# Opening phase rework: first RMSNorm with the gain applied as rows, normalised activations transposed and split one token block at a time, and the first input-projection chunks split in halves

A Trainium2 kernel in raw Bass, reviewed for correctness before it was run.

## The reference

~~~python
import jax, jax.numpy as jnp
from jax import lax
import numpy as np
D_MODEL = 1024
BATCH = 1
SEQ = 512
DEPTH = 1
HEAD_DIM = 64
A_Q_HEADS = 8
A_KV_HEADS = 2
B_Q_HEADS = 8
B_KV_HEADS = 2
A_Q = A_Q_HEADS * HEAD_DIM
A_KV = A_KV_HEADS * HEAD_DIM
B_Q = B_Q_HEADS * HEAD_DIM
B_KV = B_KV_HEADS * HEAD_DIM
IN_COLS = A_Q + 2 * A_KV + B_Q + 2 * B_KV + 2 * D_MODEL
Q_BLOCK = 128
WINDOW = 128
GRID_W = 64
ROPE_THETA = 10000.0
N_EXPERTS = 32
TOP_K = 4
D_FF = 1024
SWIGLU_LIMIT = 7.0
SWIGLU_ALPHA = 1.702
MOE_BLOCK = 128
EPS = 1e-6
NEG_INF = -1e30
kernel_name = "hybrid_gated_gqa_window_sink_moe_encoder"
def rmsnorm(x, g):
    xf = x.astype(jnp.float32)
    y = xf * lax.rsqrt(jnp.mean(xf * xf, axis=-1, keepdims=True) + EPS)
    return (y * g.astype(jnp.float32)).astype(x.dtype)
def rope_rotate(x, cos, sin):
    half = x.shape[-1] // 2
    xf = x.astype(jnp.float32)
    x1, x2 = xf[..., :half], xf[..., half:]
    c = cos[:, None, :]
    s = sin[:, None, :]
    return jnp.concatenate([x1 * c - x2 * s, x2 * c + x1 * s], axis=-1).astype(x.dtype)
def rope_1d_tables(seq):
    pos = jnp.arange(seq, dtype=jnp.float32)
    inv = ROPE_THETA ** (-jnp.arange(0, HEAD_DIM, 2, dtype=jnp.float32) / HEAD_DIM)
    ang = pos[:, None] * inv[None, :]
    return jnp.cos(ang), jnp.sin(ang)
def rope_axial_tables(seq):
    rows = seq // GRID_W
    row = jnp.broadcast_to(jnp.arange(rows, dtype=jnp.float32)[:, None], (rows, GRID_W)).reshape(-1)
    col = jnp.broadcast_to(jnp.arange(GRID_W, dtype=jnp.float32)[None, :], (rows, GRID_W)).reshape(-1)
    axis_dim = HEAD_DIM // 2
    inv = ROPE_THETA ** (-jnp.arange(0, axis_dim, 2, dtype=jnp.float32) / axis_dim)
    ang = jnp.concatenate([row[:, None] * inv[None, :], col[:, None] * inv[None, :]], axis=-1)
    return jnp.cos(ang), jnp.sin(ang)
def global_axial_gqa(q, k, v, q_gain, k_gain, cos, sin):
    bsz, seq = q.shape[0], q.shape[1]
    q = rope_rotate(rmsnorm(q, q_gain), cos, sin)
    k = rope_rotate(rmsnorm(k, k_gain), cos, sin)
    groups = A_Q_HEADS // A_KV_HEADS
    nb = seq // Q_BLOCK
    scale = HEAD_DIM ** -0.5
    qb = q.reshape(bsz, nb, Q_BLOCK, A_KV_HEADS, groups, HEAD_DIM).transpose(1, 0, 2, 3, 4, 5)
    def one_block(qblk):
        s = jnp.einsum('bqkgd,bskd->bkgqs', qblk, k, preferred_element_type=jnp.float32) * scale
        p = jax.nn.softmax(s, axis=-1).astype(v.dtype)
        return jnp.einsum('bkgqs,bskd->bqkgd', p, v)
    o = lax.map(one_block, qb)
    return o.transpose(1, 0, 2, 3, 4, 5).reshape(bsz, seq, A_Q)
def window_sink_gqa(q, k, v, sink, cos, sin):
    bsz, seq = q.shape[0], q.shape[1]
    q = rope_rotate(q, cos, sin)
    k = rope_rotate(k, cos, sin)
    groups = B_Q_HEADS // B_KV_HEADS
    nb = seq // Q_BLOCK
    span = Q_BLOCK + 2 * WINDOW
    scale = HEAD_DIM ** -0.5
    qb = q.reshape(bsz, nb, Q_BLOCK, B_KV_HEADS, groups, HEAD_DIM)
    pad = ((0, 0), (WINDOW, WINDOW), (0, 0), (0, 0))
    kpad = jnp.pad(k, pad)
    vpad = jnp.pad(v, pad)
    kidx = jnp.arange(nb)[:, None] * Q_BLOCK + jnp.arange(span)[None, :]
    kwin = kpad[:, kidx]
    vwin = vpad[:, kidx]
    n = jnp.arange(nb)[:, None, None]
    qpos = n * Q_BLOCK + jnp.arange(Q_BLOCK)[None, :, None]
    kpos = n * Q_BLOCK - WINDOW + jnp.arange(span)[None, None, :]
    mask = (jnp.abs(kpos - qpos) <= WINDOW) & (kpos >= 0) & (kpos < seq)
    s = jnp.einsum('bnqkgd,bnjkd->bnkgqj', qb, kwin, preferred_element_type=jnp.float32) * scale
    s = jnp.where(mask[None, :, None, None], s, NEG_INF)
    sink_logit = jnp.broadcast_to(
        sink.astype(jnp.float32).reshape(1, 1, B_KV_HEADS, groups, 1, 1), s.shape[:-1] + (1,))
    p = jax.nn.softmax(jnp.concatenate([s, sink_logit], axis=-1), axis=-1)[..., :-1]
    o = jnp.einsum('bnkgqj,bnjkd->bnqkgd', p.astype(v.dtype), vwin)
    return o.reshape(bsz, seq, B_Q)
def clamped_swiglu(gu):
    gate, up = gu[..., :D_FF], gu[..., D_FF:]
    gate = jnp.minimum(gate, SWIGLU_LIMIT)
    up = jnp.clip(up, -SWIGLU_LIMIT, SWIGLU_LIMIT)
    return (up + 1.0) * (gate * jax.nn.sigmoid(SWIGLU_ALPHA * gate))
def moe(h, w_router, b_router, w_gate_up, b_gate_up, w_down, b_down):
    bsz, seq, d = h.shape
    T = bsz * seq
    hf = h.reshape(T, d)
    logits = jnp.einsum('td,de->te', hf, w_router, preferred_element_type=jnp.float32) \
        + b_router.astype(jnp.float32)
    top_vals, top_idx = lax.top_k(logits, TOP_K)
    gate = jax.nn.softmax(top_vals, axis=-1)
    A = T * TOP_K
    e_flat = top_idx.reshape(A)
    tok_flat = jnp.arange(A, dtype=jnp.int32) // TOP_K
    g_flat = gate.reshape(A)
    order = jnp.argsort(e_flat, stable=True)
    e_sorted = e_flat[order]
    counts = jnp.bincount(e_flat, length=N_EXPERTS)
    padded = (counts + MOE_BLOCK - 1) // MOE_BLOCK * MOE_BLOCK
    ends_p = jnp.cumsum(padded)
    starts_p = ends_p - padded
    starts = jnp.cumsum(counts) - counts
    rank = jnp.arange(A, dtype=jnp.int32) - starts[e_sorted]
    dest = starts_p[e_sorted] + rank
    n_blocks = -(-A // MOE_BLOCK) + N_EXPERTS
    R = n_blocks * MOE_BLOCK
    row_tok = jnp.full((R,), T, jnp.int32).at[dest].set(tok_flat[order])
    row_gate = jnp.zeros((R,), jnp.float32).at[dest].set(g_flat[order])
    block_exp = jnp.minimum(
        jnp.searchsorted(ends_p, jnp.arange(n_blocks) * MOE_BLOCK, side='right'), N_EXPERTS - 1)
    h_pad = jnp.concatenate([hf, jnp.zeros((1, d), hf.dtype)], axis=0)
    xs = h_pad[row_tok].reshape(n_blocks, MOE_BLOCK, d)
    def run_block(args):
        xb, e = args
        gu = xb @ w_gate_up[e] + b_gate_up[e]
        return clamped_swiglu(gu) @ w_down[e] + b_down[e]
    ys = lax.map(run_block, (xs, block_exp)).reshape(R, d)
    ys = ys.astype(jnp.float32) * row_gate[:, None]
    out = jax.ops.segment_sum(ys, row_tok, num_segments=T + 1)[:T]
    return out.astype(h.dtype).reshape(bsz, seq, d)
def setup_inputs(seed: int = 0) -> dict:
    key = jax.random.key(seed)
    ks = jax.random.split(key, 20)
    f32 = jnp.float32
    nrm = lambda k, shape: jax.random.normal(k, shape, dtype=f32)
    L, D, E, F = DEPTH, D_MODEL, N_EXPERTS, D_FF
    return {
        "x": nrm(ks[0], (BATCH, SEQ, D)),
        "g_mix": 1.0 + 0.02 * nrm(ks[1], (L, D)),
        "w_in": nrm(ks[2], (L, D, IN_COLS)) * D ** -0.5,
        "qa_norm": 1.0 + 0.02 * nrm(ks[3], (L, HEAD_DIM)),
        "ka_norm": 1.0 + 0.02 * nrm(ks[4], (L, HEAD_DIM)),
        "sink_b": 0.5 * nrm(ks[5], (L, B_Q_HEADS)),
        "w_branch_a": nrm(ks[6], (L, A_Q, D)) * A_Q ** -0.5,
        "w_branch_b": nrm(ks[7], (L, B_Q, D)) * B_Q ** -0.5,
        "w_out": nrm(ks[8], (L, D, D)) * D ** -0.5,
        "g_ffn": 1.0 + 0.02 * nrm(ks[9], (L, D)),
        "w_router": nrm(ks[10], (L, D, E)) * D ** -0.5,
        "b_router": 0.01 * nrm(ks[11], (L, E)),
        "w_gate_up": nrm(ks[12], (L, E, D, 2 * F)) * D ** -0.5,
        "b_gate_up": 0.01 * nrm(ks[13], (L, E, 2 * F)),
        "w_down": nrm(ks[14], (L, E, F, D)) * F ** -0.5,
        "b_down": 0.01 * nrm(ks[15], (L, E, D)),
        "g_final": 1.0 + 0.02 * nrm(ks[16], (D,)),
    }
def reference(x, g_mix, w_in, qa_norm, ka_norm, sink_b, w_branch_a, w_branch_b, w_out,
              g_ffn, w_router, b_router, w_gate_up, b_gate_up, w_down, b_down, g_final):
    bsz, seq, _ = x.shape
    cos_ax, sin_ax = rope_axial_tables(seq)
    cos_1d, sin_1d = rope_1d_tables(seq)
    splits = np.cumsum([A_Q, A_KV, A_KV, B_Q, B_KV, B_KV, D_MODEL]).tolist()
    for l in range(DEPTH):
        h = rmsnorm(x, g_mix[l])
        proj = h @ w_in[l]
        qa, ka, va, qb, kb, vb, gate_a, gate_b = jnp.split(proj, splits, axis=-1)
        qa = qa.reshape(bsz, seq, A_Q_HEADS, HEAD_DIM)
        ka = ka.reshape(bsz, seq, A_KV_HEADS, HEAD_DIM)
        va = va.reshape(bsz, seq, A_KV_HEADS, HEAD_DIM)
        qb = qb.reshape(bsz, seq, B_Q_HEADS, HEAD_DIM)
        kb = kb.reshape(bsz, seq, B_KV_HEADS, HEAD_DIM)
        vb = vb.reshape(bsz, seq, B_KV_HEADS, HEAD_DIM)
        oa = global_axial_gqa(qa, ka, va, qa_norm[l], ka_norm[l], cos_ax, sin_ax)
        ob = window_sink_gqa(qb, kb, vb, sink_b[l], cos_1d, sin_1d)
        merged = jax.nn.sigmoid(gate_a) * (oa @ w_branch_a[l]) \
            + jax.nn.sigmoid(gate_b) * (ob @ w_branch_b[l])
        x = x + merged @ w_out[l]
        h2 = rmsnorm(x, g_ffn[l])
        x = x + moe(h2, w_router[l], b_router[l], w_gate_up[l], b_gate_up[l], w_down[l], b_down[l])
    return rmsnorm(x, g_final)
_drawn_inputs = setup_inputs
def setup_inputs(seed=0):
    import zlib
    import numpy as np
    out = dict(_drawn_inputs(seed))
    spreads = {}
    factors = {'g_mix': 3.598,
     'qa_norm': 6.707,
     'ka_norm': 8.0,
     'sink_b': 64.0,
     'b_gate_up': 28.463,
     'b_down': 33.095,
     'g_final': 8.153,
     'g_ffn': 3.299,
     'b_router': 4.682}
    for name, (base, spread) in spreads.items():
        noise = np.random.default_rng([zlib.crc32(name.encode()), seed]).standard_normal(out[name].shape)
        drawn = base * np.exp(spread * noise) if base else spread * noise
        out[name] = __import__('jax').numpy.asarray(drawn.astype(out[name].dtype))
    for name, factor in factors.items():
        out[name] = (out[name] * factor).astype(out[name].dtype)
    return out
~~~

## The kernel before

This version passed the check below.

Parts that the change does not touch are left out, as marked.

~~~python
import numpy as np
import concourse.bass as bass
from concourse import mybir
from contextlib import ExitStack
SEQ, D, HD = 512, 1024, 64
NT, KD = SEQ // 128, D // 128
E, FF, TOPK = 32, 1024, 4
CAP = 128
PASSES = -(-SEQ // CAP)
EPS = 1e-6
SLOT = 2048
NIN, NIN_SPLIT = 4, 3
NCH, NHI = 12, 6
SILU_TOP = 7.0 / (1.0 + float(np.exp(-1.702 * 7.0)))
def encoder_block(nc, x, g_mix, w_in, qa_norm, ka_norm, sink_b, w_branch_a, w_branch_b, w_out, g_ffn, w_router,
                  b_router, w_gate_up, b_gate_up, w_down, b_down, g_final, rope, h2buf, acc, bias_parts, out):
    F32, BF16, I32, F32R = mybir.dt.float32, mybir.dt.bfloat16, mybir.dt.int32, mybir.dt.float32r
    ALU, ACT, AX = mybir.AluOpType, mybir.ActivationFunctionType, mybir.AxisListType
    NEG = -1e30
    ROWS = SEQ + CAP
    JOBS = 16
    SCALE = HD ** -0.5
    ctx = ExitStack()
    with ctx:
        def sb(name, shape, dt=F32):
            return ctx.enter_context(nc.sbuf_tensor(name, shape, dt))
        def sem(name):
            return ctx.enter_context(nc.semaphore(name))
        ARENA = (nc.sbuf_usable_end - 196 * 1024) // 32 * 32
        def at(name, kib, shape, dt=F32):
            return nc.alloc_sbuf_tensor_at(name, shape, dt, offset=ARENA + int(kib * 1024))
        raw = at("raw", 0, [128, NIN, SLOT])
        gT = at("gates_T", 32, [128, 16, SEQ])
        zeros = at("zeros", 32, [CAP, D])
        split = at("split", 64, [128, NIN_SPLIT, 2, SLOT], F32R)
        g16 = at("g16", 96, [16, 128])
        wr = at("w_router", 98, [128, KD, E])
        gffn = at("g_ffn_rows", 100, [128, D])
        hT = at("hT", 112, [128, 2, KD, SEQ], F32R)
        xs = at("xs", 144, [128, NT, D])
        xn = at("xn", 160, [128, NT, D])
        qk = at("qk", 144, [128, NT, 20, 2, HD])
        probs = at("probs", 0, [128, 2, 4, 512])
        v_sb = at("v", 184, [128, NT, 256])
        pvs, moved = at("pvs", 184, [128, 2, SEQ]), at("moved", 86, [128, SEQ])
# ... lines 46 to 62 left out
        WO_RAW, WO_HI = (16, 24, 188, 32), (104, 88, 112, 40)
# ... lines 64 to 72 left out
        CH_AT = (48, 56, 0, 8, 16, 24, 32, 40, 80, 88, 112, 120)
        chunk = [at(f"chunk{c}", CH_AT[c], [128, SLOT]) for c in range(NCH)]
        chunk_lo = [at(f"chunk_lo{c}", CH_AT[c], [128, SLOT], F32R) for c in range(NCH)]
        HI_AT = (64, 72, 176, 160, 168, 128)
        chunk_hi = [at(f"chunk_hi{h}", HI_AT[h], [128, SLOT], F32R) for h in range(NHI)]
        XT = at("XT", 96, [128, 2, KD, CAP], F32R)
# ... lines 79 to 110 left out
        SHARED = nc.sbuf_base
        shared = sb("shared", [128, 512])
        band_r = nc.alloc_sbuf_tensor_at("band_r", [128, 3 * 128], F32R, offset=SHARED)
        ident_r = nc.alloc_sbuf_tensor_at("ident_r", [128, 128], F32R, offset=SHARED + 3 * 128 * 4)
        rp = shared[:, :].rearrange("p (c t n) -> p c t n", t=4, n=32)
        posx = shared[:, 0:128].rearrange("p (c e) -> p c e", e=E)
        ex = shared[:, 128:256].rearrange("p (c e) -> p c e", e=E)
        onehot = shared[:, 256:512].bitcast(BF16).rearrange("p (c n) -> p c n", n=CAP)
        gains = sb("gains", [128, 2, HD])
        sink = sb("sink", [128, 8])
        brt = sb("brt", [128, E])
        gcol = sb("gcol", [128, KD])
        eps = sb("eps", [128, 1])
        warm = sb("warm", [128, 1])
        ss = sb("ss", [128, NT])
        rstd = sb("rstd", [128, NT])
        hs = sb("hs", [128, NT, 10])
        negm = sb("negm", [128, 2, 4])
        psum_p = sb("psum_p", [128, 2, 4])
        rinv = sb("rinv", [128, 4, 4])
        lg = sb("lg", [128, NT, E])
# ... lines 132 to 148 left out
        ps = ctx.enter_context(nc.psum_tensor("ps", [128, 8, 512], F32))
        idx_ps = ps[0:CAP, 5, 448:453]
        ADDED = 3 * 16
# ... lines 152 to 163 left out
        ex_used = sem("ex_used")
        pool_step = sem("pool_step")
        eps_set = sem("eps_set")
        ident_set = sem("ident_set")
        pool_past = sem("pool_past")
        zero_set = sem("zero_set")
        pool_consts = sem("pool_consts")
        part_mod_set = sem("part_mod_set")
        pick_set = sem("pick_set")
        gcol_ps = sem("gcol_ps")
        gcol_ready = sem("gcol_ready")
        sq_done = sem("sq_done")
        rt_done = sem("rt_done")
        dve_step = sem("dve_step")
        xn_ready = sem("xn_ready")
        hT_ps = sem("hT_ps")
        hT_hi = sem("hT_hi")
        hT_lo = sem("hT_lo")
        proj_ps = sem("proj_ps")
        proj_out = sem("proj_out")
# ... lines 184 to 277 left out
        out_dve = sem("out_dve")
        scaled = sem("scaled")
        out_pool = sem("out_pool")
        out_stored = sem("out_stored")
        def kp(ap):
            return ap.rearrange("(k p) n -> p k n", p=128)
        IN_CHUNKS, CHUNKS = 14, 18
        chunk_src = [kp(w_in[0, s * 512:(s + 1) * 512, g * 512:(g + 1) * 512]) for g in range(7) for s in range(2)]
        chunk_src += [kp(w[0, :, h * 512:(h + 1) * 512]) for h in range(2) for w in (w_branch_a, w_branch_b)]
        def blocks(t, width):
            return t.rearrange("p (k n) -> p k n", n=width)
        def expert_src(e, c):
            q = c % 4
            if c < 8:
                w = w_gate_up[0, e, q * 256:(q + 1) * 256, (c // 4) * FF:(c // 4 + 1) * FF]
            else:
                w = w_down[0, e, q * 256:(q + 1) * 256, :]
            return w.rearrange("(k p) n -> p k n", k=2)
        def load_expert(sp, c, e):
            sp.dma_start(chunk[c][:, :].rearrange("p (k n) -> p k n", k=2), expert_src(e, c)).then_inc(expert_in[c], 16)
# ... lines 298 to 305 left out
        ENDS = (0, 1, 3, 2)
# ... lines 307 to 311 left out
        TILES = JOBS * NT
# ... lines 313 to 321 left out
        def turned(s):
# ... lines 323 to 326 left out
            if s % 8 == 2 and 18 <= s < 74 or s == 70:
                return "r", 7 if s == 70 else (s - 18) // 8
            return None
        STEPS = TILES + 9
        OUT_BANK = (6, 7, 4, 5)
        turns = [("k", 0), ("q", 0)] + [turned(s) for s in range(STEPS) if turned(s)]
        turn = {u: n for n, u in enumerate(turns)}
        block = ctx.enter_context(nc.Block())
        @block.sync
        def _(sp):
            x_v = x.rearrange("b (c p) n -> (b c) p n", p=128)
            for c in range(NT):
                sp.dma_start(xs[:, c, :], x_v[c]).then_inc(x_in[c], 16)
            def load_chunk(n):
                w = chunk_src[n]
                sp.dma_start(blocks(raw[:, n % NIN, :], w.shape[2]), w).then_inc(chunk_in[n % NIN], 16)
            for n in range(CHUNKS - 2):
                if n >= NIN:
                    sp.wait_ge(in_lo, n - NIN + 1)
                load_chunk(n)
            sp.wait_ge(turn_ps, turn["q", JOBS - 1] + 1)
            for c in range(NT):
                sp.dma_start(xs[:, c, :], x_v[c]).then_inc(xs_back, 16)
            sp.wait_ge(pT_ps, TILES)
            load_chunk(CHUNKS - 2)
            load_chunk(CHUNKS - 1)
            def load_wo(j):
                sp.dma_start(blocks(wo[j][:, :], D), kp(w_out[0, j * 256:(j + 1) * 256, :])).then_inc(wo_in[j], 16)
# ... lines 355 to 411 left out
        def _(pool):
            g = nc.gpsimd
            g.memset(eps[:, :], EPS).then_inc(eps_set, 1)
            g.memset(ident[:, :], 0.0).then_inc(pool_step, 1)
            pool.wait_ge(pool_step, 1)
            g.affine_select(out=ident[:, :], in_=ident[:, :], compare_op=ALU.not_equal, fill=1.0, base=0,
# ... lines 418 to 472 left out
            for c in range(NT):
# ... lines 474 to 479 left out
                g.tensor_tensor(q[:, :, :, 0, :], q[:, :, :, 0, :], q[:, :, :, 1, :],
                                ALU.subtract).then_inc(qk_split, 1)
            def join(j):
                pool.wait_ge(pv_out, j + 1)
# ... lines 484 to 495 left out
            def oT_rest(p):
# ... lines 497 to 499 left out
                g.tensor_tensor(lo[:, p % 4, :], o[:, p % 4, :], hi[:, p % 4, :].bitcast(F32),
                                ALU.subtract).then_inc(oT_lo, 1)
            def spread(p):
                pool.wait_ge(rinv_ready, 2 * p + 2)
# ... lines 504 to 507 left out
                g.tensor_copy(rinv_wide, rinv[:, two:two + 2, :].rearrange("p m n -> p n m").unsqueeze(3)
                              .to_broadcast([128, NT, 2, 64])).then_inc(wide_set, 1)
            pool.wait_ge(v_hi, 2)
            g.tensor_tensor(v_st[:, :, 2:4, 64:128], v_sb[:, :, 128:256].rearrange("p c (g n) -> p c g n", n=HD),
                            v_st[:, :, 2:4, 0:64].bitcast(F32), ALU.subtract).then_inc(v_lo_b, 1)
            for j in range(JOBS - 1):
                if j % 2 == 0:
                    spread(j // 2)
                join(j)
                if j == 0:
                    pool.wait_ge(br_hi_done, 2)
                    pool.wait_ge(joined, 1)
                    g.tensor_tensor(br_lo[:, 3, :], raw[:, 3, :], br_hi[3][:, :].bitcast(F32),
                                    ALU.subtract).then_inc(br_lo_done, 1)
                if j >= 2 and j % 2 == 0:
                    oT_rest(j // 2 - 1)
# ... lines 524 to 546 left out
            def scatter(n, u):
# ... lines 548 to 550 left out
                g.indirect_dma_start(out=acc, out_offset=bass.IndirectOffsetOnAxis(ap=idx[:, u:u + 1], axis=0),
                                     in_=ysb, in_offset=None, compute_op=ALU.add).then_inc(scattered, 16)
            with pool.Fori(0, lead, 4) as i4:
                for u in range(4):
# ... lines 555 to 562 left out
            pool.wait_ge(gfin_in, 16)
            first = fin[:, ENDS[0], :]
            pool.wait_ge(inv_ready, 1)
            g.tensor_scalar(first, first, rstd[:, ENDS[0]:ENDS[0] + 1], None, ALU.mult).then_inc(scaled, 1)
            pool.wait_ge(scaled, 1)
            g.tensor_tensor(first, first, gfin, ALU.mult).then_inc(out_pool, 1)
        @block.scalar
        def _(act):
            a = nc.scalar
            act.dma_start(g16[0:8, :], g_mix.rearrange("l (k p) -> (l k) p", p=128)).then_inc(g_mix_in, 16)
            act.wait_ge(eps_set, 1)
            a.activation(warm[:, :], eps[:, :], ACT.Sqrt)
            for c in range(NT):
                act.wait_ge(x_in[c], 16)
                a.activation(xn[:, c, :], xs[:, c, :], ACT.Square, accum_out=ss[:, c:c + 1]).then_inc(sq_done, 1)
                act.wait_ge(sq_done, c + 1)
                a.activation(ss[:, c:c + 1], ss[:, c:c + 1], ACT.Sqrt, bias=eps[:, 0:1],
                             scale=1.0 / D).then_inc(rt_done, 1)
            act.dma_start(rp, rope.rearrange("(c p) t n -> p c t n", p=128)).then_inc(consts_in, 16)
            act.dma_start(gains[:, 0, :], qa_norm[0:1, :].to_broadcast([128, HD])).then_inc(consts_in, 16)
            act.dma_start(gains[:, 1, :], ka_norm[0:1, :].to_broadcast([128, HD])).then_inc(consts_in, 16)
            act.dma_start(sink[:, :], sink_b[0:1, :].to_broadcast([128, 8])).then_inc(consts_in, 16)
            act.dma_start(brt[:, :], b_router[0:1, :].to_broadcast([128, E])).then_inc(consts_in, 16)
            def in_split_hi(n):
                if n >= IN_CHUNKS:
                    return
                act.wait_ge(chunk_in[n % NIN], 16 * (n // NIN + 1))
                m = n - NIN_SPLIT
                if m >= 0 and m % 2 == 0:
                    act.wait_ge(in_used, m // 2 + 1)
                elif m >= 0:
                    act.wait_ge(proj_ps, 4 * (m // 2) + 4)
                a.activation(split[:, n % NIN_SPLIT, 0, :], raw[:, n % NIN, :], ACT.Copy).then_inc(in_hi, 1)
            in_split_hi(0)
            act.wait_ge(gcol_ready, 1)
            for k in range(KD):
                act.wait_ge(hT_ps, k + 1)
                a.activation(hT[:, 0, k, :], ps[:, k, :], ACT.Copy, scale=gcol[:, k:k + 1]).then_inc(hT_hi, 1)
                if k % 4 == 3:
                    in_split_hi(1 + k // 4)
            def project_out(n):
                grp, c = n // NT, n % NT
                act.wait_ge(proj_ps, n + 1)
                src = ps[:, n % 4 if grp < 6 else 4 + n % 4, :]
                if grp >= 3:
                    a.activation(gT[:, n - 12, :], src, ACT.Sigmoid if grp < 6 else ACT.Copy).then_inc(proj_out, 1)
                    return
                if grp == 0:
                    a.activation(qk[:, c, 0:8, 0, :], src.rearrange("p (h n) -> p h n", n=HD),
                                 ACT.Copy).then_inc(proj_out, 1)
                    return
# ... lines 614 to 620 left out
            def head_root(c):
                act.wait_ge(hs_ready, c + 1)
                a.activation(hs[:, c, :], hs[:, c, :], ACT.Sqrt, bias=eps[:, 0:1],
                             scale=1.0 / HD).then_inc(hrt_done, 1)
            def qk_round(c):
                act.wait_ge(rope_done, c + 1)
# ... lines 627 to 631 left out
            def branch_hi(n):
                m = n % NIN
                act.wait_ge(chunk_in[m], 16 * (n // NIN + 1))
                a.activation(br_hi[m][:, :], raw[:, m, :], ACT.Copy).then_inc(br_hi_done, 1)
            def exps(i):
                j, n = divmod(i, NT)
# ... lines 638 to 653 left out
                if j == 0:
                    act.wait_ge(v_lo, 1)
                    act.wait_ge(v_lo_b, 1)
                a.activation(pvs[:, j % 2, :], ps[:, 6 + j % 2, :], ACT.Copy).then_inc(pv_out, 1)
            def oT_round(p):
                act.wait_ge(turn_out, turn["r", p] + 1)
                o, hi = (oTa, oTa_hi) if p < 4 else (oTb, oTb_hi)
                a.activation(hi[:, p % 4, :], o[:, p % 4, :], ACT.Copy).then_inc(oT_hi, 1)
            act.wait_ge(xn_ready, NT)
            act.wait_ge(hT_ps, KD)
            for grp in range(6):
                if grp == 1:
                    act.wait_ge(pool_consts, 1)
                    a.activation(ones_r[:, :], onesb[:, :], ACT.Copy).then_inc(attn_consts, 1)
                    act.wait_ge(consts_in, 80)
                    a.activation(sink_r[:, 0, :], sink[:, :], ACT.Copy).then_inc(sink_top, 1)
                if grp == 3:
                    act.wait_ge(scattered, ADDED)
                if grp:
# ... lines 673 to 688 left out
                if grp == 2:
                    head_root(1)
            a.activation(warm[:, :], eps[:, :], ACT.Exp)
            branch_hi(IN_CHUNKS)
            a.activation(ident_r[:, :], ident[:, :], ACT.Copy).then_inc(attn_consts, 1)
            a.activation(band_r[:, :], band[:, :], ACT.Copy).then_inc(attn_consts, 1)
            project_out(24)
            k_round(0)
            project_out(25)
            act.wait_ge(in_lo, IN_CHUNKS)
            for i in range(3):
                exps(i)
            project_out(26)
            exps(3)
            project_out(27)
            def v_round(m):
                a.activation(v_st[:, :, 2 * m:2 * m + 2, 0:64],
                             v_sb[:, :, 128 * m:128 * m + 128].rearrange("p c (g n) -> p c g n", n=HD),
                             ACT.Copy).then_inc(v_hi, 1)
            v_round(0)
            for s in range(6, STEPS):
# ... lines 710 to 723 left out
                if s == 66:
                    act.dma_start(wr[:, :, :], kp(w_router[0])).then_inc(late_in, 16)
                    act.dma_start(gffn[:, :], g_ffn[0:1, :].to_broadcast([128, D])).then_inc(late_in, 16)
            oT_round(7)
            a.activation(gT[:, 12:16, :], gT[:, 12:16, :], ACT.Sigmoid).then_inc(gates_late, 1)
# ... lines 729 to 756 left out
            def root(c):
                act.wait_ge(x1_ready, 2 * c + 2)
                act.dma_start(act_v[c], xs[:, c, :]).then_inc(rows_stored, 16)
                a.activation(xn2[c], xs[:, c, :], ACT.Square, accum_out=ss[:, c:c + 1]).then_inc(sq2_done, 1)
                act.wait_ge(sq2_done, c + 1)
                a.activation(ss[:, c:c + 1], ss[:, c:c + 1], ACT.Sqrt, bias=eps[:, 0:1],
                             scale=1.0 / D).then_inc(rt2_done, 1)
            def store_rows(c):
                act.wait_ge(xn2_ready, c + 1)
# ... lines 766 to 791 left out
            def index(n, col):
# ... lines 793 to 795 left out
                a.activation(s1[:, :], f5[:, 1:2], ACT.Identity, bias=idle_row[0:CAP, 0:1],
                             scale=idle_neg[0:CAP, 0:1]).then_inc(part_ready, 1)
                a.activation(s2[:, :], f5[:, 2:3], ACT.Identity, bias=f5[:, 3:4]).then_inc(part_ready, 1)
                act.wait_ge(part_ready, 2 * n + 1)
                a.activation(idx[:, col], f5[:, 0:1], ACT.Identity, bias=s1[:, 0:1]).then_inc(idx_ready, 1)
                act.wait_ge(part_ready, 2 * n + 2)
                a.activation(gates[:, col], f5[:, 4:5], ACT.Identity, bias=s2[:, 0:1]).then_inc(gates_set, 1)
            def rows_hi(n, half):
                act.wait_ge(xt_ps, n)
                a.activation(XT[:, 0, 4 * half:4 * half + 4, :].rearrange("p k n -> p (k n)"),
                             ps[:, 6 + half, 0:4 * CAP], ACT.Copy).then_inc(xt_hi, 1)
            def hidden_hi(n):
                act.wait_ge(hidT_ps, n)
# ... lines 809 to 826 left out
            def sigmoid(used):
                act.wait_ge(ex_used, used)
                a.activation(sg, ps[0:CAP, 0:2, :].rearrange("p t n -> p (t n)"), ACT.Sigmoid,
                             scale=1.702).then_inc(sig_done, 1)
            a.activation(warm[:, :], eps[:, :], ACT.Sigmoid)
            sigmoid(6)
# ... lines 833 to 835 left out
            def rows_out(i, used):
# ... lines 837 to 841 left out
                a.activation(ysb, ps[0:CAP, 4:6, :].rearrange("p t n -> p (t n)"), ACT.Copy,
                             scale=gate_c[:, 0:1]).then_inc(y_ready, 1)
            def act_item(i, nxt, before=True):
                if nxt:
# ... lines 846 to 878 left out
            act_item(last_item, False)
            act.dma_start(gfin, g_final.rearrange("(l n) -> l n", l=1).to_broadcast([128, D])).then_inc(gfin_in, 16)
            act.wait_ge(gates_set, last_item + 1)
            a.activation(gate_c[:, :], gates[:, 3:4], ACT.Copy).then_inc(gate_ready, 1)
            act.wait_ge(ex_used, order(last_item, 11, False) + 3)
            act.wait_ge(gate_ready, last_item + 1)
            for t in range(2):
                a.activation(y_hi[:, t * 512:(t + 1) * 512], ps[0:CAP, 4 + t, :], ACT.Copy,
                             scale=gate_c[:, 0:1]).then_inc(y_top, 1)
            a.activation(warm[:, :], eps[:, :], ACT.Sqrt)
            for n, c in enumerate(ENDS):
                act.wait_ge(sums_ready, n + 1)
                a.activation(fin_sq[:, c, :], fin[:, c, :], ACT.Square, accum_out=ss[:, c:c + 1]).then_inc(fsq_done, 1)
                act.wait_ge(fsq_done, n + 1)
                a.activation(ss[:, c:c + 1], ss[:, c:c + 1], ACT.Sqrt, bias=eps[:, 0:1],
                             scale=1.0 / D).then_inc(frt_done, 1)
        @block.vector
        def _(dve):
            v = nc.vector
            steps = [0]
            def link(ins):
                steps[0] += 1
                ins.then_inc(dve_step, 1)
                dve.wait_ge(dve_step, steps[0])
            for c in range(NT):
                dve.wait_ge(rt_done, c + 1)
                link(v.reciprocal(rstd[:, c:c + 1], ss[:, c:c + 1]))
                v.tensor_scalar(xn[:, c, :], xs[:, c, :], rstd[:, c:c + 1], None, ALU.mult).then_inc(xn_ready, 1)
                if c == 0:
                    dve.wait_ge(gcol_ps, 1)
                    v.tensor_copy(gcol[:, :], ps[:, 7, 0:KD]).then_inc(gcol_ready, 1)
            dve.wait_ge(gcol_ready, 1)
            def in_split_lo(n):
                if n >= IN_CHUNKS:
                    return
                dve.wait_ge(in_hi, n + 1)
                v.tensor_tensor(split[:, n % NIN_SPLIT, 1, :], raw[:, n % NIN, :],
                                split[:, n % NIN_SPLIT, 0, :].bitcast(F32), ALU.subtract).then_inc(in_lo, 1)
            in_split_lo(0)
            for k in range(KD):
                dve.wait_ge(hT_hi, k + 1)
                v.scalar_tensor_tensor(out=hT[:, 1, k, :], in0=ps[:, k, :], scalar=gcol[:, k:k + 1],
                                       in1=hT[:, 0, k, :].bitcast(F32), op0=ALU.mult,
                                       op1=ALU.subtract).then_inc(hT_lo, 1)
                if k % 4 == 3:
                    in_split_lo(1 + k // 4)
            for n in range(NIN_SPLIT, 7):
                in_split_lo(n)
            dve.wait_ge(consts_in, 80)
            dve.wait_ge(sink_top, 1)
            link(v.tensor_tensor(sink_r[:, 1, :], sink[:, :], sink_r[:, 0, :].bitcast(F32), ALU.subtract))
            top, rest = (sink_r[:, m, :].bitcast(F32).unsqueeze(2).to_broadcast([128, 8, 2]) for m in range(2))
            link(v.tensor_scalar(sink_2[:, :, :], top, ident[:, 0:1], None, ALU.mult))
            v.scalar_tensor_tensor(out=sink_2[:, :, :], in0=rest, scalar=ident[:, 1:2],
                                   in1=sink_2[:, :, :].bitcast(F32), op0=ALU.mult, op1=ALU.add).then_inc(attn_consts, 1)
            for c in range(NT):
                dve.wait_ge(proj_out, 8 + c + 1)
# ... lines 936 to 968 left out
            def branch_lo(n):
                m = n % NIN
                dve.wait_ge(br_hi_done, n - IN_CHUNKS + 1)
                v.tensor_tensor(br_lo[:, m, :], raw[:, m, :], br_hi[m][:, :].bitcast(F32),
                                ALU.subtract).then_inc(br_lo_done, 1)
            def k_rest(g):
                dve.wait_ge(k_top, g + 1)
                v.tensor_tensor(k_lo[g % 2][:, :], ps[:, 3, :], k_hi[g % 2][:, :].bitcast(F32),
                                ALU.subtract).then_inc(turn_out, 1)
            def q_out(j):
                dve.wait_ge(turn_ps, turn["q", j] + 1)
                v.tensor_scalar(q_st[j % 4][:, :], ps[:, 3, :], SCALE, None, ALU.mult).then_inc(turn_out, 1)
            def scale_out(p):
                dve.wait_ge(turn_ps, turn["r", p] + 1)
# ... lines 983 to 987 left out
                o = (oTa if p < 4 else oTb)[:, p % 4, :]
                v.tensor_tensor(o, o, ps[:, 3, :], ALU.mult).then_inc(turn_out, 1)
            def pT_remain(i):
                j, kb = tile(i)
                lo, hi = span(j, kb)
                dve.wait_ge(pT_top, i + 1)
                v.tensor_tensor(pT_lo[:, kb, lo:hi], ps[:, 4 + i % 2, lo:hi], pT_hi[:, kb, lo:hi].bitcast(F32),
                                ALU.subtract).then_inc(pT_rest, 1)
            def row_max(i):
                j, n = divmod(i, NT)
# ... lines 998 to 1000 left out
            def inverse(j):
                dve.wait_ge(exps_done, 4 * j + 4)
                v.reciprocal(rinv[:, j % 4, :], psum_p[:, j % 2, :]).then_inc(rinv_ready, 1)
            branch_lo(IN_CHUNKS)
            k_rest(0)
            q_out(0)
            for s in range(1, STEPS):
# ... lines 1008 to 1014 left out
                if s == 6:
                    dve.wait_ge(v_hi, 1)
                    v.tensor_tensor(v_st[:, :, 0:2, 64:128],
                                    v_sb[:, :, 0:128].rearrange("p c (g n) -> p c g n", n=HD),
                                    v_st[:, :, 0:2, 0:64].bitcast(F32), ALU.subtract).then_inc(v_lo, 1)
                if 0 <= s - 7 < TILES:
                    pT_remain(s - 7)
# ... lines 1022 to 1029 left out
            v.tensor_tensor(oTb_lo[:, 3, :], oTb[:, 3, :], oTb_hi[:, 3, :].bitcast(F32),
                            ALU.subtract).then_inc(oT_last, 1)
            def merge_lo(c):
                dve.wait_ge(mT_hi_done, c + 1)
                v.tensor_tensor(mT_lo[:, c, :], mT[:, c, :], mT_hi[c].bitcast(F32),
                                ALU.subtract).then_inc(mT_lo_done, 1)
            def wo_split_lo(j):
                dve.wait_ge(wo_hi_done, j + 1)
                v.tensor_tensor(wo_lo[j][:, :], wo[j][:, :], wo_hi[j][:, :].bitcast(F32),
                                ALU.subtract).then_inc(wo_lo_done, 1)
            for c in range(KD):
                dve.wait_ge(branch_ps, c + 1)
# ... lines 1042 to 1056 left out
            def residual(n):
# ... lines 1058 to 1061 left out
                half = xs[:, c, t * 512:(t + 1) * 512]
                v.tensor_tensor(half, half, ps[:, OUT_BANK[n % 4], :], ALU.add).then_inc(x1_ready, 1)
            def norm(c):
                dve.wait_ge(rt2_done, c + 1)
# ... lines 1066 to 1068 left out
                v.scalar_tensor_tensor(out=xn2[c], in0=xs[:, c, :], scalar=rstd[:, c:c + 1], in1=gffn[:, :],
                                       op0=ALU.mult, op1=ALU.mult).then_inc(xn2_ready, 1)
            def h2_out(c):
                dve.wait_ge(h2T_ps, c + 1)
# ... lines 1073 to 1076 left out
            def choose(c):
# ... lines 1078 to 1081 left out
                link(v.max(m8[:, :], lg[:, c, :]))
                v.tensor_scalar(negl[:, c:c + 1], m8[:, 0:1], -1.0, None, ALU.mult).then_inc(lg_ready, 1)
                link(v.tensor_copy(m8x[:, 0:TOPK], m8[:, 0:TOPK]))
                link(v.match_replace(out=repl[:, :], in_to_replace=m8x[:, :], in_values=lg[:, c, :],
                                     imm_value=-3e38))
                v.tensor_scalar(mask[:, c, :], repl[:, :], -3e38, None, ALU.is_equal).then_inc(mask_ready, 1)
            def softmax(c0, c1):
                dve.wait_ge(ex_done, c1)
# ... lines 1090 to 1099 left out
            def ex_split_lo(i, c, nxt=True, first=False):
                at = c if first else order(i, c, nxt) if c >= 4 else order(i - 1, c, nxt)
                dve.wait_ge(ex_hi, at + 1)
                v.tensor_tensor(chunk_lo[c][:, :], chunk[c][:, :], chunk_hi[hi_slot(c, nxt, first)][:, :].bitcast(F32),
                                ALU.subtract).then_inc(ex_lo, 1)
            link(v.memset(m8x[:, :], 3e38))
            dve.wait_ge(part_mod_set, 4)
# ... lines 1107 to 1128 left out
            link(v.scalar_tensor_tensor(out=posx[:, :, :], in0=ps[:, 4, 0:128].rearrange("p (c e) -> p c e", e=E),
                                        scalar=1024.0, in1=mask[:, :, :], op0=ALU.add, op1=ALU.mult))
            v.tensor_scalar(posx[:, :, :], posx[:, :, :], -1024.0, None, ALU.add).then_inc(route_ready, 1)
            softmax(3, 4)
            dve.wait_ge(route_ready, 1)
            def serve(n):
                e, b = n % E, n // E
                off = slice(b * CAP, (b + 1) * CAP) if isinstance(n, int) else bass.ds(b * CAP, CAP)
                v.tensor_tensor(onehot, iota_all[:, off].unsqueeze(1).to_broadcast([128, NT, CAP]),
                                posx[:, :, bass.ds(e, 1)].to_broadcast([128, NT, CAP]),
                                ALU.is_equal).then_inc(onehot_ready, 1)
            def rows_lo(n, half):
                dve.wait_ge(xt_hi, 2 * n + half - 1)
                v.tensor_tensor(XT[:, 1, 4 * half:4 * half + 4, :].rearrange("p k n -> p (k n)"),
                                ps[:, 6 + half, 0:4 * CAP],
                                XT[:, 0, 4 * half:4 * half + 4, :].rearrange("p k n -> p (k n)").bitcast(F32),
                                ALU.subtract).then_inc(xt_lo, 1)
            def hidden_lo(n):
                dve.wait_ge(hidT_hi, n)
                v.tensor_tensor(hidT[:, 1, :, :].rearrange("p (t k) n -> p t (k n)", t=2), ps[:, 6:8, 0:4 * CAP],
                                hidT[:, 0, :, :].rearrange("p (t k) n -> p t (k n)", t=2).bitcast(F32),
                                ALU.subtract).then_inc(hidT_lo, 1)
            dve.wait_ge(iota_set, 1)
            serve(0)
# ... lines 1153 to 1170 left out
            def glu(n):
                dve.wait_ge(sig_done, n)
                v.tensor_tensor(sg, ps[0:CAP, 0:2, :].rearrange("p t n -> p (t n)"), sg,
                                ALU.mult).then_inc(glu_ready, 1)
            for c in range(4, 8):
                ex_split_lo(0, c)
            glu(1)
            def dve_item(i, nxt):
# ... lines 1179 to 1197 left out
                v.scalar_tensor_tensor(out=hid, in0=sg, scalar=SILU_TOP, in1=hid, op0=ALU.min,
                                       op1=ALU.mult).then_inc(hid_ready, 1)
                if nxt:
                    rows_lo(i + 2, 1)
# ... lines 1202 to 1215 left out
            for t in range(2):
                half = slice(t * 512, (t + 1) * 512)
                dve.wait_ge(y_top, t + 1)
                v.scalar_tensor_tensor(out=y_lo[:, half], in0=ps[0:CAP, 4 + t, :], scalar=gate_c[:, 0:1],
                                       in1=y_hi[:, half].bitcast(F32), op0=ALU.mult, op1=ALU.subtract).then_inc(y_rest, 1)
            def add_up(n):
                c = ENDS[n]
# ... lines 1223 to 1226 left out
            def finish(n):
                c = ENDS[n]
                dve.wait_ge(frt_done, n + 1)
                v.reciprocal(rstd[:, c:c + 1], ss[:, c:c + 1]).then_inc(inv_ready, 1)
                if n:
                    dve.wait_ge(inv_ready, n + 1)
                    v.scalar_tensor_tensor(out=fin[:, c, :], in0=fin[:, c, :], scalar=rstd[:, c:c + 1], in1=gfin,
                                           op0=ALU.mult, op1=ALU.mult).then_inc(out_dve, 1)
            dve.wait_ge(gfin_in, 16)
            add_up(0)
# ... lines 1237 to 1243 left out
        @block.tensor
        def _(pe):
            t_ = nc.tensor
            mm = t_.matmul
            def mm_split(dst, lhsT, rhs, start, stop):
                mm(dst, lhsT(0), rhs(0), start=start, stop=False)
                mm(dst, lhsT(0), rhs(1), start=False, stop=False)
                return mm(dst, lhsT(1), rhs(0), start=False, stop=stop)
            pe.wait_ge(ident_set, 1)
            pe.wait_ge(g_mix_in, 16)
            t_.transpose(ps[:, 7, 0:KD], g16[0:KD, :], ident[0:KD, 0:KD]).then_inc(gcol_ps, 1)
            pe.wait_ge(gcol_ready, 1)
            for c in range(NT):
                pe.wait_ge(xn_ready, c + 1)
                for k in range(KD):
                    last = t_.transpose(ps[:, k, c * 128:(c + 1) * 128], xn[:, c, k * 128:(k + 1) * 128], ident[:, :])
                    if c == NT - 1:
                        last.then_inc(hT_ps, 1)
            def turn_in(kind, n):
                x = turn[kind, n]
                if x:
                    pe.wait_ge(turn_out, x)
                else:
                    pe.wait_ge(proj_out, 24)
                    pe.wait_ge(qk_split, NT)
                for c in range(NT):
                    col = slice(c * 128, (c + 1) * 128)
                    if kind == "r":
                        if c == 0:
# ... lines 1273 to 1339 left out
                    values(s - 8)
                if turned(s):
                    turn_in(*turned(s))
            for grp in range(7):
                for c in range(4):
                    n = 4 * grp + c
                    if n >= 4:
                        pe.wait_ge(proj_out, n - 3)
                    for k in range(KD):
                        if n == 0:
                            pe.wait_ge(hT_lo, k + 1)
                        elif n < 4 and k == 0:
                            pe.wait_ge(hT_lo, KD)
                        m = 2 * grp + k // 4
                        if c == 0 and k % 4 == 0:
                            pe.wait_ge(in_lo, m + 1)
                        def w(part, lo=0, hi=512):
                            at = (k % 4) * 512
                            return split[:, m % NIN_SPLIT, part, at + lo:at + hi]
                        if grp < 3:
                            last = mm_split(ps[:, n % 4, :], lambda p: hT[:, p, k, c * 128:(c + 1) * 128], w,
                                            start=(k == 0), stop=(k == KD - 1))
                        else:
                            last = mm_split(ps[:, n % 4 if grp < 6 else 4 + n % 4, :], lambda p: w(p, c * 128, (c + 1) * 128),
                                            lambda p: hT[:, p, k, :], start=(k == 0), stop=(k == KD - 1))
# ... lines 1365 to 1586 left out
_INS = ['x', 'g_mix', 'w_in', 'qa_norm', 'ka_norm', 'sink_b', 'w_branch_a', 'w_branch_b', 'w_out', 'g_ffn', 'w_router',
# ... lines 1588 to 1597 left out
def kernel(**inputs):
# ... lines 1599 to 1603 left out
    for name in _INS:
        a = np.ascontiguousarray(inputs[name])
        arrays[f"in_{name}"] = a
        args.append(nc.dram_tensor(f"in_{name}", a.shape, mybir.dt.from_np(a.dtype), kind="ExternalInput").ap())
    tables = rope_tables()
    arrays["rope_tables"] = tables
    args.append(nc.dram_tensor("rope_tables", tables.shape, f32, kind="ExternalInput").ap())
    args.append(nc.dram_tensor("h2_rows", (SEQ + CAP, D), f32, kind="Internal").ap())
    args.append(nc.dram_tensor("sum_rows", (SEQ + CAP, D), f32, kind="Internal").ap())
    args.append(nc.dram_tensor("bias_parts", (128, 2 * FF), mybir.dt.bfloat16, kind="Internal").ap())
    args.append(nc.dram_tensor("out", (1, SEQ, D), f32, kind="ExternalOutput").ap())
# ... lines 1615 to 1618 left out
~~~

## The change

The opening of the kernel is turned into a pipeline over the four 128-token blocks, so that the first projection matmuls start once one block is ready and not after all of `x` has been normalised and transposed. `g_mix` is broadcast to all partitions and multiplied in with the normalisation, which removes the gain column and its transpose. Each block's transposes go to a pair of PSUM banks among 4 to 7, alternating, and are placed in the middle of the previous block's accumulation group. The first two weight chunks are split in halves, the input loads are interleaved, and the small constant loads move to the sync queue.

~~~diff
--- before.py
+++ after.py
@@ -32,9 +32,9 @@
         raw = at("raw", 0, [128, NIN, SLOT])
         gT = at("gates_T", 32, [128, 16, SEQ])
         zeros = at("zeros", 32, [CAP, D])
         split = at("split", 64, [128, NIN_SPLIT, 2, SLOT], F32R)
-        g16 = at("g16", 96, [16, 128])
+        gmix = at("g_mix_rows", 44, [128, D])
         wr = at("w_router", 98, [128, KD, E])
         gffn = at("g_ffn_rows", 100, [128, D])
         hT = at("hT", 112, [128, 2, KD, SEQ], F32R)
         xs = at("xs", 144, [128, NT, D])
@@ -118,9 +118,8 @@
         onehot = shared[:, 256:512].bitcast(BF16).rearrange("p (c n) -> p c n", n=CAP)
         gains = sb("gains", [128, 2, HD])
         sink = sb("sink", [128, 8])
         brt = sb("brt", [128, E])
-        gcol = sb("gcol", [128, KD])
         eps = sb("eps", [128, 1])
         warm = sb("warm", [128, 1])
         ss = sb("ss", [128, NT])
         rstd = sb("rstd", [128, NT])
@@ -169,10 +168,8 @@
         zero_set = sem("zero_set")
         pool_consts = sem("pool_consts")
         part_mod_set = sem("part_mod_set")
         pick_set = sem("pick_set")
-        gcol_ps = sem("gcol_ps")
-        gcol_ready = sem("gcol_ready")
         sq_done = sem("sq_done")
         rt_done = sem("rt_done")
         dve_step = sem("dve_step")
         xn_ready = sem("xn_ready")
@@ -283,8 +280,10 @@
             return ap.rearrange("(k p) n -> p k n", p=128)
         IN_CHUNKS, CHUNKS = 14, 18
         chunk_src = [kp(w_in[0, s * 512:(s + 1) * 512, g * 512:(g + 1) * 512]) for g in range(7) for s in range(2)]
         chunk_src += [kp(w[0, :, h * 512:(h + 1) * 512]) for h in range(2) for w in (w_branch_a, w_branch_b)]
+        def split_parts(n):
+            return n + min(n, 2)
         def blocks(t, width):
             return t.rearrange("p (k n) -> p k n", n=width)
         def expert_src(e, c):
             q = c % 4
@@ -334,16 +333,28 @@
         block = ctx.enter_context(nc.Block())
         @block.sync
         def _(sp):
             x_v = x.rearrange("b (c p) n -> (b c) p n", p=128)
-            for c in range(NT):
+            def load_x(c):
                 sp.dma_start(xs[:, c, :], x_v[c]).then_inc(x_in[c], 16)
             def load_chunk(n):
                 w = chunk_src[n]
                 sp.dma_start(blocks(raw[:, n % NIN, :], w.shape[2]), w).then_inc(chunk_in[n % NIN], 16)
-            for n in range(CHUNKS - 2):
-                if n >= NIN:
-                    sp.wait_ge(in_lo, n - NIN + 1)
+            load_x(0)
+            load_chunk(0)
+            load_x(1)
+            load_chunk(1)
+            load_x(2)
+            load_x(3)
+            load_chunk(2)
+            load_chunk(3)
+            sp.dma_start(rp, rope.rearrange("(c p) t n -> p c t n", p=128)).then_inc(consts_in, 16)
+            sp.dma_start(gains[:, 0, :], qa_norm[0:1, :].to_broadcast([128, HD])).then_inc(consts_in, 16)
+            sp.dma_start(gains[:, 1, :], ka_norm[0:1, :].to_broadcast([128, HD])).then_inc(consts_in, 16)
+            sp.dma_start(sink[:, :], sink_b[0:1, :].to_broadcast([128, 8])).then_inc(consts_in, 16)
+            sp.dma_start(brt[:, :], b_router[0:1, :].to_broadcast([128, E])).then_inc(consts_in, 16)
+            for n in range(NIN, CHUNKS - 2):
+                sp.wait_ge(in_lo, split_parts(n - NIN + 1))
                 load_chunk(n)
             sp.wait_ge(turn_ps, turn["q", JOBS - 1] + 1)
             for c in range(NT):
                 sp.dma_start(xs[:, c, :], x_v[c]).then_inc(xs_back, 16)
@@ -568,22 +579,21 @@
             g.tensor_tensor(first, first, gfin, ALU.mult).then_inc(out_pool, 1)
         @block.scalar
         def _(act):
             a = nc.scalar
-            act.dma_start(g16[0:8, :], g_mix.rearrange("l (k p) -> (l k) p", p=128)).then_inc(g_mix_in, 16)
+            act.dma_start(gmix[:, :], g_mix[0:1, :].to_broadcast([128, D])).then_inc(g_mix_in, 16)
             act.wait_ge(eps_set, 1)
             a.activation(warm[:, :], eps[:, :], ACT.Sqrt)
-            for c in range(NT):
+            def mix_root(c):
                 act.wait_ge(x_in[c], 16)
                 a.activation(xn[:, c, :], xs[:, c, :], ACT.Square, accum_out=ss[:, c:c + 1]).then_inc(sq_done, 1)
                 act.wait_ge(sq_done, c + 1)
                 a.activation(ss[:, c:c + 1], ss[:, c:c + 1], ACT.Sqrt, bias=eps[:, 0:1],
                              scale=1.0 / D).then_inc(rt_done, 1)
-            act.dma_start(rp, rope.rearrange("(c p) t n -> p c t n", p=128)).then_inc(consts_in, 16)
-            act.dma_start(gains[:, 0, :], qa_norm[0:1, :].to_broadcast([128, HD])).then_inc(consts_in, 16)
-            act.dma_start(gains[:, 1, :], ka_norm[0:1, :].to_broadcast([128, HD])).then_inc(consts_in, 16)
-            act.dma_start(sink[:, :], sink_b[0:1, :].to_broadcast([128, 8])).then_inc(consts_in, 16)
-            act.dma_start(brt[:, :], b_router[0:1, :].to_broadcast([128, E])).then_inc(consts_in, 16)
+            def first_in_hi(n, half):
+                act.wait_ge(chunk_in[n], 16)
+                cols = slice(half * 1024, half * 1024 + 1024)
+                a.activation(split[:, n, 0, cols], raw[:, n, cols], ACT.Copy).then_inc(in_hi, 1)
             def in_split_hi(n):
                 if n >= IN_CHUNKS:
                     return
                 act.wait_ge(chunk_in[n % NIN], 16 * (n // NIN + 1))
@@ -592,15 +602,26 @@
                     act.wait_ge(in_used, m // 2 + 1)
                 elif m >= 0:
                     act.wait_ge(proj_ps, 4 * (m // 2) + 4)
                 a.activation(split[:, n % NIN_SPLIT, 0, :], raw[:, n % NIN, :], ACT.Copy).then_inc(in_hi, 1)
-            in_split_hi(0)
-            act.wait_ge(gcol_ready, 1)
-            for k in range(KD):
-                act.wait_ge(hT_ps, k + 1)
-                a.activation(hT[:, 0, k, :], ps[:, k, :], ACT.Copy, scale=gcol[:, k:k + 1]).then_inc(hT_hi, 1)
-                if k % 4 == 3:
-                    in_split_hi(1 + k // 4)
+            def hT_round(c):
+                act.wait_ge(hT_ps, c + 1)
+                a.activation(hT[:, 0, :, c * 128:(c + 1) * 128],
+                             ps[:, 4 + c % 2 * 2:6 + c % 2 * 2, :].rearrange("p t (k n) -> p (t k) n", n=128),
+                             ACT.Copy).then_inc(hT_hi, 1)
+            mix_root(0)
+            first_in_hi(0, 0)
+            hT_round(0)
+            first_in_hi(0, 1)
+            mix_root(1)
+            first_in_hi(1, 0)
+            first_in_hi(1, 1)
+            hT_round(1)
+            mix_root(2)
+            hT_round(2)
+            mix_root(3)
+            hT_round(3)
+            in_split_hi(2)
             def project_out(n):
                 grp, c = n // NT, n % NT
                 act.wait_ge(proj_ps, n + 1)
                 src = ps[:, n % 4 if grp < 6 else 4 + n % 4, :]
@@ -659,9 +680,9 @@
                 act.wait_ge(turn_out, turn["r", p] + 1)
                 o, hi = (oTa, oTa_hi) if p < 4 else (oTb, oTb_hi)
                 a.activation(hi[:, p % 4, :], o[:, p % 4, :], ACT.Copy).then_inc(oT_hi, 1)
             act.wait_ge(xn_ready, NT)
-            act.wait_ge(hT_ps, KD)
+            act.wait_ge(hT_ps, NT)
             for grp in range(6):
                 if grp == 1:
                     act.wait_ge(pool_consts, 1)
                     a.activation(ones_r[:, :], onesb[:, :], ACT.Copy).then_inc(attn_consts, 1)
@@ -694,9 +715,9 @@
             a.activation(band_r[:, :], band[:, :], ACT.Copy).then_inc(attn_consts, 1)
             project_out(24)
             k_round(0)
             project_out(25)
-            act.wait_ge(in_lo, IN_CHUNKS)
+            act.wait_ge(in_lo, split_parts(IN_CHUNKS))
             for i in range(3):
                 exps(i)
             project_out(26)
             exps(3)
@@ -899,30 +920,45 @@
             def link(ins):
                 steps[0] += 1
                 ins.then_inc(dve_step, 1)
                 dve.wait_ge(dve_step, steps[0])
-            for c in range(NT):
-                dve.wait_ge(rt_done, c + 1)
-                link(v.reciprocal(rstd[:, c:c + 1], ss[:, c:c + 1]))
-                v.tensor_scalar(xn[:, c, :], xs[:, c, :], rstd[:, c:c + 1], None, ALU.mult).then_inc(xn_ready, 1)
-                if c == 0:
-                    dve.wait_ge(gcol_ps, 1)
-                    v.tensor_copy(gcol[:, :], ps[:, 7, 0:KD]).then_inc(gcol_ready, 1)
-            dve.wait_ge(gcol_ready, 1)
             def in_split_lo(n):
                 if n >= IN_CHUNKS:
                     return
-                dve.wait_ge(in_hi, n + 1)
+                dve.wait_ge(in_hi, split_parts(n + 1))
                 v.tensor_tensor(split[:, n % NIN_SPLIT, 1, :], raw[:, n % NIN, :],
                                 split[:, n % NIN_SPLIT, 0, :].bitcast(F32), ALU.subtract).then_inc(in_lo, 1)
-            in_split_lo(0)
-            for k in range(KD):
-                dve.wait_ge(hT_hi, k + 1)
-                v.scalar_tensor_tensor(out=hT[:, 1, k, :], in0=ps[:, k, :], scalar=gcol[:, k:k + 1],
-                                       in1=hT[:, 0, k, :].bitcast(F32), op0=ALU.mult,
-                                       op1=ALU.subtract).then_inc(hT_lo, 1)
-                if k % 4 == 3:
-                    in_split_lo(1 + k // 4)
+            def first_in_lo(n, half):
+                dve.wait_ge(in_hi, 2 * n + half + 1)
+                cols = slice(half * 1024, half * 1024 + 1024)
+                v.tensor_tensor(split[:, n, 1, cols], raw[:, n, cols], split[:, n, 0, cols].bitcast(F32),
+                                ALU.subtract).then_inc(in_lo, 1)
+            def mix_norm(c):
+                dve.wait_ge(rt_done, c + 1)
+                link(v.reciprocal(rstd[:, c:c + 1], ss[:, c:c + 1]))
+                if c == 0:
+                    dve.wait_ge(g_mix_in, 16)
+                v.scalar_tensor_tensor(out=xn[:, c, :], in0=xs[:, c, :], scalar=rstd[:, c:c + 1], in1=gmix[:, :],
+                                       op0=ALU.mult, op1=ALU.mult).then_inc(xn_ready, 1)
+            def hT_rest(c):
+                dve.wait_ge(hT_hi, c + 1)
+                cols = slice(c * 128, c * 128 + 128)
+                v.tensor_tensor(hT[:, 1, :, cols],
+                                ps[:, 4 + c % 2 * 2:6 + c % 2 * 2, :].rearrange("p t (k n) -> p (t k) n", n=128),
+                                hT[:, 0, :, cols].bitcast(F32), ALU.subtract).then_inc(hT_lo, 1)
+            mix_norm(0)
+            first_in_lo(0, 0)
+            hT_rest(0)
+            first_in_lo(0, 1)
+            mix_norm(1)
+            first_in_lo(1, 0)
+            first_in_lo(1, 1)
+            hT_rest(1)
+            mix_norm(2)
+            hT_rest(2)
+            mix_norm(3)
+            hT_rest(3)
+            in_split_lo(2)
             for n in range(NIN_SPLIT, 7):
                 in_split_lo(n)
             dve.wait_ge(consts_in, 80)
             dve.wait_ge(sink_top, 1)
@@ -1249,17 +1285,17 @@
                 mm(dst, lhsT(0), rhs(0), start=start, stop=False)
                 mm(dst, lhsT(0), rhs(1), start=False, stop=False)
                 return mm(dst, lhsT(1), rhs(0), start=False, stop=stop)
             pe.wait_ge(ident_set, 1)
-            pe.wait_ge(g_mix_in, 16)
-            t_.transpose(ps[:, 7, 0:KD], g16[0:KD, :], ident[0:KD, 0:KD]).then_inc(gcol_ps, 1)
-            pe.wait_ge(gcol_ready, 1)
-            for c in range(NT):
+            def mix_turn(c):
                 pe.wait_ge(xn_ready, c + 1)
+                if c >= 2:
+                    pe.wait_ge(hT_lo, c - 1)
                 for k in range(KD):
-                    last = t_.transpose(ps[:, k, c * 128:(c + 1) * 128], xn[:, c, k * 128:(k + 1) * 128], ident[:, :])
-                    if c == NT - 1:
-                        last.then_inc(hT_ps, 1)
+                    last = t_.transpose(ps[:, 4 + c % 2 * 2 + k // 4, k % 4 * 128:k % 4 * 128 + 128],
+                                        xn[:, c, k * 128:(k + 1) * 128], ident[:, :])
+                last.then_inc(hT_ps, 1)
+            mix_turn(0)
             def turn_in(kind, n):
                 x = turn[kind, n]
                 if x:
                     pe.wait_ge(turn_out, x)
@@ -1345,15 +1381,17 @@
                     n = 4 * grp + c
                     if n >= 4:
                         pe.wait_ge(proj_out, n - 3)
                     for k in range(KD):
-                        if n == 0:
-                            pe.wait_ge(hT_lo, k + 1)
-                        elif n < 4 and k == 0:
-                            pe.wait_ge(hT_lo, KD)
+                        if n < 3 and k == 4:
+                            mix_turn(n + 1)
+                        if n < 4 and k == 0:
+                            pe.wait_ge(hT_lo, n + 1)
                         m = 2 * grp + k // 4
-                        if c == 0 and k % 4 == 0:
-                            pe.wait_ge(in_lo, m + 1)
+                        if n == 0 and k % 2 == 0:
+                            pe.wait_ge(in_lo, k // 2 + 1)
+                        elif c == 0 and k % 4 == 0:
+                            pe.wait_ge(in_lo, split_parts(m + 1))
                         def w(part, lo=0, hi=512):
                             at = (k % 4) * 512
                             return split[:, m % NIN_SPLIT, part, at + lo:at + hi]
                         if grp < 3:
~~~

## The check

The check is the build for the chip, then a run in the instruction-level simulator with its race detector on. The run must end, and the outputs must be finite and agree with the reference within bounds. The ways it can end:

A. it passes
B. a data race: two accesses to the same memory (SBUF, PSUM or DRAM) that nothing orders, a PSUM bank conflict among them
C. a semaphore race: a wait that different increments can meet, or an increment or clear that is not ordered with a wait and can change what the wait sees
D. deadlock or hang: instructions wait on each other for ever, whether the build finds the cycle, the simulator stops, or the run times out
E. NaN or inf turns up in an output or on the way
F. wrong values: finite, but they differ from the reference by more than the check allows
G. a read of memory that was never written or still holds another tile's data, or an access out of bounds
H. the build refuses the kernel: no space, an operand or instruction that the hardware rules do not allow, or a check of the builder such as low-precision accumulation
I. the chip stops the program with an error

## The review, before the run

**Semaphore counts for the weight split.** Chunks 0 and 1 now give two increments each on `in_hi` and `in_lo`, and the other twelve give one, so each total is 16.
- `split_parts(n)` = n + min(n, 2) yields 2, 4, 5, 6, … 16, which fits every shown wait.
- The sync engine reloads `raw[0]` at `in_lo` 2, `raw[1]` at 4 and `raw[2]` at 5. Each value comes after both halves were read by ScalarE and VectorE.
- For n = 0, `pe.wait_ge(in_lo, k // 2 + 1)` asks for 1, 2, 3, 4 at k = 0, 2, 4, 6. A half of 1024 columns is two k blocks of 512, so each wait covers exactly what is read.
- Group 1 asks for 5 and 6, and group 6 for 15 and 16.
- `first_in_lo` waits for `2 * n + half + 1` = 1 to 4, in the order in which ScalarE increments.

**Deadlock across the four engines.**
- `mix_turn(1)` stands at n = 0, k = 4. It needs `xn_ready` 2, from `mix_norm(1)`, which follows `first_in_lo(0, 1)`. That needs `in_hi` 2, which follows `hT_round(0)`, and this needs only `mix_turn(0)`.
- `mix_turn(2)` needs `xn_ready` 3. PE reaches it after `in_lo` 4 and `hT_lo` 2, and VectorE gives both before `mix_norm(2)`.
- `mix_turn(3)` needs `xn_ready` 4, after `hT_lo` 3 for n = 2. VectorE runs `hT_rest(2)` and then `mix_norm(3)`.
- ScalarE's order (`mix_root(2)`, `hT_round(2)`, `mix_root(3)`, `hT_round(3)`) never waits for a later step.
- The `hT_ps` wait became `NT`, matching four increments. No n < 4 waits on `proj_out`. No cycle was found.

**PSUM banks.** Blocks 0 and 2 use banks 4–5, and blocks 1 and 3 use banks 6–7. Reuse is held by `pe.wait_ge(hT_lo, c - 1)`. `hT_lo` comes from VectorE, which waited on `hT_hi`, so both readers are done. ScalarE and VectorE read one block's banks in turn. The open accumulation groups are in banks 0–3, so a transpose cannot clear their written-bits; the Trainium skill (PSUM — Partial Sum Buffer) limits that clearing to the written bank. Group 6 returns to banks 4–7 after PE has waited for `hT_lo` 4.

**`hT` reads.** Group 0 for block c reads only columns of block c and waits `hT_lo` n + 1. Later blocks are written to disjoint bytes meanwhile. The strided writes interleave in address, but so do the `v_st` writes of the version that passed.

**`xs`, `xn`, `qk` overlap.** `project_out` writes `qk` over both only after `xn_ready` 4 and `hT_ps` 4, when the last transpose has read `xn`.

**`gmix`.** It lies at 44–48 KiB, which is rows 6–7 of `gT`, clear of `zeros` at 32–36. VectorE waits `g_mix_in` 16 before its first read. ScalarE writes those rows at n = 18 and 19, after `xn_ready` 4, so all reads are done.

**Lost orderings.** VectorE reads `ident` for `sink_2`. It is still ordered through `ident_set`, the transpose, `hT_ps` and `hT_hi`. The five constant loads still total 80 on `consts_in`, and their destinations have no earlier shown user.

**Shapes and rules.** `"p t (k n) -> p (t k) n"` merges strides 512 and 4 × 128, giving [128, 8, 128] to match `hT[:, 0, :, cols]`. ScalarE and VectorE reads over two banks already exist elsewhere. `scalar_tensor_tensor` has the form used in `norm`.

**Numerics.** The gain moves before an exact transpose, and the hi/lo split is unchanged. A change of one fp32 rounding could move a router near-tie, which is unlikely.

**Least trust.** The address of `gmix` deserves the least. Some buffers are placed in parts not shown, and one alive early at 44–48 KiB would collide. An unshown wait on the old `in_lo` or `hT_lo` counts, or an unshown use of `gcol`, is the second doubt.

Chances: A 0.85, B 0.05, C 0.01, D 0.03, E 0.005, F 0.025, G 0.01, H 0.015, I 0.005.

Forecast: A

## The result

The version passed the check. It also gave the right result on a Trainium2 chip.

## Why

The version passed in the simulator and gave the right result on a trn2 chip. No variant with a part left out is shown, so every "would have" and "could have" below is reasoning and was not run.

**Semaphore counts.** Chunks 0 and 1 now raise `in_hi` and `in_lo` twice each, and `split_parts(n)` converts a number of chunks into the new count. The sync engine's `sp.wait_ge(in_lo, split_parts(n - NIN + 1))` gives 2 at n = 4, so chunk 4 replaces `raw[0]` only after both halves of chunk 0 have been subtracted. The old count of 1 would have let that load overwrite columns 1024 to 2047 while ScalarE or VectorE still had to read them.

The same holds for `dve.wait_ge(in_hi, split_parts(n + 1))` at n = 2, which asks for 5. The old value 3 was already met by the first half of chunk 1, so VectorE could have read `split` slot 2 before ScalarE wrote it.

**First accumulation group.** At n = 0 PE waits `in_lo` 1, 2, 3, 4 at k = 0, 2, 4, 6. Each half holds two k blocks of 512 columns, so each wait covers the next two blocks.

**Transposes inside an open group.** `mix_turn(n + 1)` runs at k = 4, while the group in bank `n % 4` (banks 0 to 3) is half summed. The transposes write only banks 4 to 7: `ps[:, 4 + c % 2 * 2 + k // 4, ...]`. The old destination `ps[:, k, ...]` would have put transposes into banks 0 to 3, over a partial sum.

**Reuse of banks 4 to 7.** Blocks 0 and 2 share banks 4–5, and blocks 1 and 3 share 6–7. PE reaches `mix_turn(2)` inside n = 1, after `pe.wait_ge(hT_lo, n + 1)` has asked for 2. It reaches `mix_turn(3)` inside n = 2, after that wait has asked for 3. The `pe.wait_ge(hT_lo, c - 1)` inside `mix_turn` asks for 1 and 2, so it is already met. VectorE raises `hT_lo` only after waiting for `hT_hi`, so both readers of the old block have finished.

**No cycle.** In VectorE's order, `mix_norm(1)` stands before `first_in_lo(1, 0)`. In PE's order, `mix_turn(1)` stands before the wait for `in_lo` 3. The two orders agree. Had `act.wait_ge(hT_ps, KD)` stayed at 8, ScalarE would have waited for a count to which the shown code adds only four.

**Shared addresses.** `gmix` occupies 44 to 48 KiB, which is rows 6 and 7 of `gT`. `project_out` writes those rows at n = 18 and 19, after `act.wait_ge(xn_ready, NT)`, and so after the last read of `gmix`. `qk` covers `xs` and `xn`; `project_out` writes it after that wait and `act.wait_ge(hT_ps, NT)`.

**Same-engine read.** `link(v.reciprocal(...))` waits before `rstd` is used as a scalar. The Trainium skill page "VectorE: DVE Perf Modes" says such an operand can otherwise be read stale.

**Numbers.** The gain is multiplied in before the transpose in place of after it, and the hi/lo split is kept.

**Not settled.** The result does not show how large the error margin was or whether the pipeline is faster.

## On a chip

The chip run was right, but a right result shows only the timing that occurred. The Trainium skill page "PSUM — Partial Sum Buffer" says two engines that touch one bank and quadrant at once are not arbitrated and raise an error, so the new bank sharing rests on the `hT_ps`, `hT_hi` and `hT_lo` waits in the code and not on observed timing.

## The review in hindsight

The forecast was right. The deciding step was counting `in_hi` and `in_lo` anew ("yields 2, 4, 5, 6, … 16") and checking each wait against the half-chunk it covers, followed by walking the four engines' orders around `mix_turn`.

One statement is loose: "Reuse is held by `pe.wait_ge(hT_lo, c - 1)`". PE has already waited for a larger `hT_lo` at k = 0 of the same n, so this wait adds nothing in the present order. The conclusion stands, but the line that carries the order is `pe.wait_ge(hT_lo, n + 1)`.

The defence of the interleaved `hT` writes by comparison with the `v_st` writes is an analogy. The firmer ground was already in the review: the columns are disjoint. The doubt about the address of `gmix` was fair, and the passing run answers it.

## What to carry to other kernels

When one step of a loop is cut into pieces that each increment its semaphores, these count differently from then on, so recompute every wait on them, including reload waits and final totals. When work that clears written-bits, such as a transpose, is moved into the middle of a PSUM accumulation group, check that it writes another bank, or other quadrants, than the open group. When a helper semaphore is removed, trace which remaining chain still orders the data that it used to cover. When a buffer gets a new fixed address, find the last earlier user and the first later writer of those bytes, and the waits that keep each apart from the new use.
